# A change to a kernel

A Trainium2 kernel in raw Bass. Each change is traced through the code before it is run; then its result is given, and at the end why.

## The inputs

From the reference program:

~~~python
D_MODEL = 1024
BATCH = 1
SEQ = 1024
DEPTH = 2
CHUNK = 64
N_MIXERS = 2
EPS = 1e-6
A_HEADS = 16
A_HEAD_DIM = 64
A_Q_RANK = 256
A_KV_RANK = 128
IDX_HEADS = 8
IDX_DIM = 64
TOPK_MAX = 256
Q_BLOCK = 128
A_PROJ = A_Q_RANK + A_KV_RANK + IDX_DIM + IDX_HEADS
B_HEAD = 64
B_HEADS = D_MODEL // B_HEAD
DECAY_RANK = 64
AAA_RANK = 64
GATE_RANK = 128
GN_EPS = 64e-5
D_FF = 2816
CONV_W = 3
N_A = (DEPTH + 1) // 2
N_B = DEPTH // 2
kernel_name = 'hybrid_dsa_rwkv7_convffn_adaln'
_drawn_inputs = setup_inputs
def setup_inputs(seed: int = 0) -> dict:
    key = jax.random.key(seed)
    ks = iter(jax.random.split(key, 48))
    f32 = jnp.float32
    D = D_MODEL
    H, dh, C = A_HEADS, A_HEAD_DIM, A_KV_RANK
    def nrm(shape, scale):
        return jax.random.normal(next(ks), shape, f32) * scale
    def gain(shape):
        return 1.0 + nrm(shape, 0.05)
    return {
        'x': nrm((BATCH, SEQ, D), 1.0),
        'c': nrm((BATCH, D), 1.0),
        'ada_w': nrm((DEPTH, D, 6 * D), 0.5 * D ** -0.5),
        'ada_b': nrm((DEPTH, 6 * D), 0.02),
        'norm_mix': gain((DEPTH, D)),
        'norm_ffn': gain((DEPTH, D)),
        'norm_final': gain((D,)),
        'a_w_in': nrm((N_A, D, A_PROJ), D ** -0.5),
        'a_q_norm': gain((N_A, A_Q_RANK)),
        'a_kv_norm': gain((N_A, C)),
        'a_kidx_g': gain((N_A, IDX_DIM)),
        'a_kidx_b': nrm((N_A, IDX_DIM), 0.02),
        'a_w_uq': nrm((N_A, A_Q_RANK, H * dh), A_Q_RANK ** -0.5),
        'a_w_qi': nrm((N_A, A_Q_RANK, IDX_HEADS * IDX_DIM), A_Q_RANK ** -0.5),
        'a_w_uk': nrm((N_A, H, C, dh), C ** -0.5),
        'a_w_uv': nrm((N_A, H, C, dh), C ** -0.5),
        'a_w_o': nrm((N_A, H * dh, D), (H * dh) ** -0.5),
        'b_mu': jax.random.uniform(next(ks), (N_B, 6, D), f32),
        'b_w_r': nrm((N_B, D, D), D ** -0.5),
        'b_w_k': nrm((N_B, D, D), D ** -0.5),
        'b_w_v': nrm((N_B, D, D), D ** -0.5),
        'b_w_o': nrm((N_B, D, D), D ** -0.5),
        'b_w0': nrm((N_B, D), 0.5),
        'b_w1': nrm((N_B, D, DECAY_RANK), D ** -0.5),
        'b_w2': nrm((N_B, DECAY_RANK, D), 0.5 * DECAY_RANK ** -0.5),
        'b_a0': nrm((N_B, D), 0.1),
        'b_a1': nrm((N_B, D, AAA_RANK), D ** -0.5),
        'b_a2': nrm((N_B, AAA_RANK, D), 0.5 * AAA_RANK ** -0.5),
        'b_g1': nrm((N_B, D, GATE_RANK), D ** -0.5),
        'b_g2': nrm((N_B, GATE_RANK, D), GATE_RANK ** -0.5),
        'b_k_k': 0.85 + nrm((N_B, D), 0.05),
        'b_k_a': gain((N_B, D)),
        'b_r_k': nrm((N_B, B_HEADS, B_HEAD), 0.1),
        'b_gn_g': gain((N_B, D)),
        'b_gn_b': nrm((N_B, D), 0.02),
        'f_w_up': nrm((DEPTH, D, 2 * D_FF), D ** -0.5),
        'f_conv_w': nrm((DEPTH, CONV_W, 2 * D_FF), 0.6),
        'f_conv_b': nrm((DEPTH, 2 * D_FF), 0.02),
        'f_w_down': nrm((DEPTH, D_FF, D), D_FF ** -0.5),
    }
def setup_inputs(seed=0):
    import zlib
    import numpy as np
    out = dict(_drawn_inputs(seed))
    spreads = {}
    factors = {'a_q_norm': 2.908,
     'a_kv_norm': 6.264,
     'a_kidx_b': 5.265,
     'b_w1': 4.368,
     'b_w2': 4.084,
     'b_a0': 5.909,
     'b_k_k': 200.0,
     'b_k_a': 5.175,
     'b_gn_g': 27.645,
     'b_gn_b': 38.073,
     'f_conv_b': 6.689,
     'norm_ffn': 4.375}
    for name, (base, spread) in spreads.items():
        noise = np.random.default_rng([zlib.crc32(name.encode()), seed]).standard_normal(out[name].shape)
        drawn = base * np.exp(spread * noise) if base else spread * noise
        out[name] = __import__('jax').numpy.asarray(drawn.astype(out[name].dtype))
    for name, factor in factors.items():
        out[name] = (out[name] * factor).astype(out[name].dtype)
    return out
~~~

## The kernel

This version passes the check below. Parts that the changes do not touch are left out, as marked.

~~~python
from collections import namedtuple
from contextlib import ExitStack
import concourse.bass as bass
from concourse import mybir
F32 = mybir.dt.float32
F32R = mybir.dt.float32r
U8 = mybir.dt.uint8
I32 = mybir.dt.int32
I16 = mybir.dt.int16
BF16 = mybir.dt.bfloat16
ACT = mybir.ActivationFunctionType
ALU = mybir.AluOpType
# ... lines 13 to 18 left out
HALF = 512
NH = S // HALF
PAIRS = KT
# ... lines 22 to 24 left out
A_HEADS, A_DH = 16, 64
# ... lines 26 to 59 left out
def alloc(k, stack):
    nc = k.nc
    k.sb = lambda name, shape, dt=F32: stack.enter_context(nc.sbuf_tensor(name, shape, dt))
    k.sem = lambda name: stack.enter_context(nc.semaphore(name))
# ... lines 64 to 70 left out
    k.ps = [stack.enter_context(nc.psum_tensor(f"ps{i}", [P, S], F32)) for i in range(4)]
# ... lines 72 to 75 left out
    k.w_landed = [k.sem(f"w_landed{i}") for i in range(2)]
# ... lines 77 to 103 left out
def split_block(k, pool, s, kts, b, hi0):
    for n, tiles in enumerate((slice(0, kts // 2), slice(kts // 2, kts))):
# ... lines 106 to 111 left out
def stream_loop(k, trips, blocks, extra=None):
    b0, landed0, hi0, count = k.blocks, list(k.landed), k.hi_extra, len(blocks)
    def load(sp, i):
        for n, (source, kts) in enumerate(blocks):
# ... lines 116 to 118 left out
            sp.dma_start(k.w_raw[n % 2][:, 0:kts, :], source(i)).then_inc(k.w_landed[n % 2], 16)
    def split(pool, i):
        for n, (_, kts) in enumerate(blocks):
            s, b = n % 2, i * count + (b0 + n)
            pool.wait_ge(k.w_landed[s], i * (8 * count) + (landed0[s] + 16 * (n // 2) + 16))
# ... lines 124 to 146 left out
def stream_pieces(k, blocks):
# ... lines 148 to 152 left out
    def sp_part(sp):
        for n, pieces in enumerate(blocks):
            sp.wait_ge(k.w_split, b0 + n + 1)
            for c0, c1, src in pieces:
                sp.dma_start(k.w_raw[n % 2][:, :, c0:c1], src).then_inc(k.w_landed[n % 2], 16)
    def pool_part(pool):
        for n in range(len(blocks)):
            pool.wait_ge(k.w_landed[n % 2], waits[n])
# ... lines 161 to 174 left out
def setup_stage(k, a):
# ... lines 176 to 188 left out
    front = NormFront(k, [t[:, :] for t in nsq], k.ps[0][:, HALF:HALF + TT])
# ... lines 190 to 237 left out
    def pe_part(pe):
# ... lines 239 to 247 left out
        for g in range(2 * KT):
# ... lines 249 to 251 left out
            out = k.ps[1 + bank // 2][:, (bank % 2) * HALF:(bank % 2 + 1) * HALF]
# ... lines 253 to 265 left out
    def act_part(act):
# ... lines 267 to 286 left out
        for g in range(0, 2 * KT, 2):
            bank = g % 6
            act.wait_ge(x_t, g + 1)
            act.activation(k.h[:, g // 2, 0:HALF], k.ps[1 + bank // 2][:, (bank % 2) * HALF:(bank % 2 + 1) * HALF],
                           ACT.Copy).then_inc(x_act, 1)
# ... lines 292 to 295 left out
    def dve_part(dve):
# ... lines 297 to 299 left out
        for g in range(1, 2 * KT, 2):
            bank = g % 6
            dve.wait_ge(x_t, g + 1)
            dve.tensor_copy(k.h[:, g // 2, HALF:S], k.ps[1 + bank // 2][:, (bank % 2) * HALF:(bank % 2 + 1) * HALF]
# ... lines 304 to 372 left out
def norm_stage(k, gain, layer=None, which=None, hi=None, lo=None, plain=None, keep=None, t=None):
# ... lines 374 to 410 left out
    def dve_part(dve):
# ... lines 412 to 428 left out
        for half in range(halves):
            cols = slice(half * (S // halves), (half + 1) * (S // halves))
            for kt in range(KT):
# ... lines 432 to 437 left out
                out = t[kt % 2][:, :] if modulated else plain(kt)[:, cols]
                dve.scalar_tensor_tensor(out=out, in0=k.h[:, kt, cols], scalar=scale[:, kt:kt + 1], in1=bcast[:, cols],
# ... lines 440 to 447 left out
def ffn_stage(k, a, layer):
# ... lines 449 to 465 left out
        before = 3 * k.stages
# ... lines 467 to 529 left out
    def pe_up(pe, T, O, b, first=False, mod=None):
        if first:
# ... lines 532 to 534 left out
            for kt in range(KT):
                pe.wait_ge(k.nm["lo"], norm0 + kt + 1)
                for n in range(2):
                    wait_split(k, pe, b + n, kt)
                    for half in range(NH):
                        cols = slice(half * HALF, (half + 1) * HALF)
                        last = passes3(pe, k.ps[n][:, cols], k.w_hi[n][:, kt, :], k.w_lo[n][:, kt, :],
                                       hn_hi[:, kt, cols], hn_lo[:, kt, cols], kt == 0, kt == KT - 1)
                    if kt == KT - 1:
                        last.then_inc(k.w_used, 1)
        for n in range(2 if first else 0, UPS):
# ... lines 546 to 553 left out
            for kt in range(KT):
                wait_split(k, pe, b + n, kt)
                for half in range(NH):
                    cols = slice(half * HALF, (half + 1) * HALF)
                    last = passes3(pe, k.ps[n][:, cols], k.w_hi[n % 2][:, kt, :], k.w_lo[n % 2][:, kt, :],
                                   hn_hi[:, kt, cols], hn_lo[:, kt, cols], kt == 0, kt == KT - 1)
            last.then_inc(k.w_used, 1)
    def pe_down(pe, T, O, b, q, T_up=None):
        for m in range(KT):
# ... lines 563 to 568 left out
            for kt in range(FF_TILES):
                wait_split(k, pe, b + m, kt, FF_TILES)
                for half in range(NH):
                    cols = slice(half * HALF, (half + 1) * HALF)
                    last = passes3(pe, k.ps[m % banks][:, cols], k.w_hi[m % 2][:, kt, :], k.w_lo[m % 2][:, kt, :],
                                   g_hi[:, q * FF_TILES + kt, cols], g_lo[:, q * FF_TILES + kt, cols],
# ... lines 575 to 594 left out
    def act_up(act, i, q, T, b, slot):
        col = lambda base, s: k.pc[:, bass.ds(i * (2 * FF_TILES) + (q * FF_TILES + s + base), 1)]
        for s in range(FF_TILES):
            for wi in range(2):
                block_done(k, act, b + (2 * s + wi))
                act.wait_ge(f["g_free"], T + (s + 1))
                act.activation(u[wi][:, 2:S + 2], k.ps[2 * s + wi][:, :], ACT.Copy).then_inc(f["u_copy"], 1)
# ... lines 602 to 606 left out
            act.activation(g_hi[:, slot * FF_TILES + s, :], c[1][:, :], ACT.Copy).then_inc(f["g_hi"], 1)
# ... lines 608 to 626 left out
    def dve_down(dve, b, last=False):
# ... lines 628 to 670 left out
        dve_down(dve, b2, last=True)
    front = NormFront(k, [t[:, 0:S] for t in u], k.ps[3][:, HALF:HALF + TT], sg[:, :])
# ... lines 673 to 676 left out
def split_tiles(k, name, src, hi, lo, landed=None):
    hi_done, lo_done = k.sem(name + "_hi_done"), k.sem(name + "_lo_done")
    def act_part(act):
        for kt in range(KT):
            if landed:
                act.wait_ge(landed[kt], 16)
            act.activation(hi[:, kt, :], src[:, kt, :], ACT.Copy).then_inc(hi_done, 1)
# ... lines 684 to 691 left out
def project_residual(k, name, w, nsq, x_hi, x_lo, x_ready, gate_col):
    b0 = stream_loop(k, None, [(lambda i, m=m: w[:, :, m * P:(m + 1) * P], KT) for m in range(KT)])
    resid = k.sem(name + "_resid")
    front = NormFront(k, [nsq[:, i, :] for i in range(2)], k.ps[3][:, HALF:HALF + TT], nsq[:, 2, :])
    def pe_part(pe):
        for m in range(KT):
            if m >= 3:
                pe.wait_ge(resid, m - 2)
            for kt in range(KT):
# ... lines 701 to 703 left out
                for n in range(NH):
                    cols = slice(n * HALF, (n + 1) * HALF)
                    last = passes3(pe, k.ps[m % 3][:, cols], k.w_hi[m % 2][:, kt, :], k.w_lo[m % 2][:, kt, :],
                                   x_hi[:, kt, cols], x_lo[:, kt, cols], kt == 0, kt == KT - 1)
# ... lines 708 to 723 left out
def dsa_stage(k, a):
# ... lines 725 to 727 left out
    before = 3 * k.stages
# ... lines 729 to 745 left out
    ckv_t = r1[:, 0:S]
    w_uk = r1[:, S:2 * S].rearrange("p (h d) -> p h d", d=A_DH)
# ... lines 748 to 750 left out
    rel1 = [r1[:, 5 * S + i * HALF:5 * S + (i + 1) * HALF] for i in range(2)]
    qi1 = r1[:, 6 * S:8 * S].rearrange("p (m q) -> p m q", q=HALF)
# ... lines 753 to 755 left out
    rel2 = [[x[b][e][:, HALF:S] for e in range(2)] for b in range(2)]
    qi2 = [lat[:, c:c + 2 * P] for c in (0, 2 * P, 4 * P, S)]
    rbc = lat[:, S + 2 * P:S + 6 * P]
    equal = lat[:, 2 * S:2 * S + HALF].bitcast(BF16)
    rank = lat[:, 2 * S + HALF:3 * S].bitcast(I16)
# ... lines 761 to 772 left out
    k_t = sb(scratch, "k_t", [P, PAIRS, S])
# ... lines 774 to 783 left out
    sem = {n: sems.enter_context(nc.semaphore("d_" + n)) for n in (
        "w_landed", "spilled", "kidx_low",
# ... lines 786 to 788 left out
        "qi_ps", "qi_sb", "pre_ps", "pre_sb",
# ... lines 790 to 798 left out
    def hs(h):
        return slice(64 * h, 64 * h + 64)
    def bank(i):
        return k.ps[i // 2][:, (i % 2) * HALF:(i % 2 + 1) * HALF]
# ... lines 803 to 807 left out
    BATCHES = ((2, 3, 4, 5), (6, 7))
    BITS = 32
    SIGNED = (5,)
    COMMON = 20
    SEARCHES = (((2, 3, 4), 5, 0, BITS), ((6, 7), None, 0, COMMON), ((6,), None, COMMON, BITS), ((7,), None, COMMON, BITS))
# ... lines 813 to 816 left out
    def signs_at(i, r):
        return r if i == 0 else BITS
# ... lines 819 to 822 left out
    def units(batch):
        return [(s, c, min(c + HALF, keys(s))) for s in batch for c in range(0, keys(s), HALF)]
    U1, U2 = units(BATCHES[0]), units(BATCHES[1])
    NU2 = len(U2)
    def sp_part(sp):
        sp.wait_ge(k.stage_done, before)
        for dst, src in ((w_uq, a.a_w_uq[0].rearrange("(t p) n -> p t n", p=P)),
                         (w_qi, a.a_w_qi[0].rearrange("(t p) n -> p t n", p=P)),
                         (w_uv.rearrange("p (h d) -> p h d", d=A_DH), a.a_w_uv[0].rearrange("h c d -> c h d")),
                         (w_uk, a.a_w_uk[0].rearrange("h c d -> c h d"))):
            sp.dma_start(dst, src).then_inc(sem["w_landed"], 16)
# ... lines 834 to 851 left out
    def pe_prep(pe):
        def block(m, kt):
            wait_split(k, pe, b0 + m, kt)
            for n in range(NH):
                cols = slice(n * HALF, (n + 1) * HALF)
                last = passes3(pe, k.ps[m][:, cols], k.w_hi[m % 2][:, kt, :], k.w_lo[m % 2][:, kt, :],
                               hn_hi[:, kt, cols], hn_lo[:, kt, cols], kt == 0, kt == KT - 1)
# ... lines 859 to 869 left out
        for n in range(NH):
            cols = slice(n * HALF, (n + 1) * HALF)
            last = pe.matmul(k.ps[2][0:64, cols], cmat[:, :], kidx[0:64, cols], start=True, stop=True)
# ... lines 873 to 898 left out
    def act_prep(act):
        for m, dst in enumerate((q_lat[:, 0, :], q_lat[:, 1, :], ckv_t, kidx[:, :])):
            block_done(k, act, b0 + m)
            act.activation(dst, k.ps[m][:, :], ACT.Copy).then_inc(sem["evac"], 1)
# ... lines 903 to 910 left out
    def dve_prep(dve):
# ... lines 912 to 939 left out
        for m, (dst, gain) in enumerate(((q_lat[:, 0, :], PCOL["a_q_norm"]), (q_lat[:, 1, :], PCOL["a_q_norm"] + 1),
                                         (ckv_t, PCOL["a_kv_norm"]))):
# ... lines 942 to 957 left out
    def chunk0(A, e=0):
# ... lines 959 to 963 left out
    def qk_pe(pe, A):
        s, m = A // PAIRS, A % PAIRS
        qs = slice(s * P, (s + 1) * P)
        if A == 0:
            pe.wait_ge(sem["pre_sb"], 3 * PAIRS)
        pe.wait_ge(sem["x_min"], 2 * A)
        for c in range(0, keys(s), HALF):
            e = min(c + HALF, keys(s))
            for h in range(2):
                last = pe.matmul(k.ps[h][:, c:e], o_t[hs(h), m, qs], k_t[hs(h), m, c:e], start=True, stop=True)
        last.then_inc(sem["qk_ps"], 1)
    def transposes_pe(pe, A):
        nb = blocks(A)
        for e in range(2):
            pe.wait_ge(sem["x_exp"], 2 * A + e + 1)
            for j in range(chunks(A)):
                c = chunk0(A, e) + j
                if c >= 2:
                    pe.wait_ge(sem["t_sb"], c - 1)
                for i, t in enumerate(range(4 * j, min(4 * j + 4, nb))):
                    last = pe.transpose(bank(4 + c % 2)[:, i * P:(i + 1) * P], x[A % 2][e][:, t * P:(t + 1) * P],
                                        k.ident[:, :])
                last.then_inc(sem["t_ps"], 1)
    def values_pe(pe, A):
        m, nb = A % PAIRS, blocks(A)
        pe.wait_ge(sem["t_sb"], chunks_end(A))
        if A % 4 == 0 and A:
            pe.wait_ge(sem["o_sb"], A // 4)
        for t in range(nb):
            for e in range(2):
                last = pe.matmul(bank(6)[hs(e), (A % 4) * P:(A % 4 + 1) * P], v[:, t, (2 * m + e) * A_DH:(2 * m + e + 1) * A_DH],
                                 p_t[A % 2][e][:, t, :], start=t == 0, stop=t == nb - 1)
        last.then_inc(sem["pv"], 1)
    def sums_pe(pe, g):
        c = sum_chunk(g)
        pe.wait_ge(sem["rsum"], g + 1)
        pe.wait_ge(sem["t_sb"], c - 1)
        for i in range(4):
            for e in range(2):
                h = 8 * (g % 2) + 2 * i + e
                last = pe.matmul(bank(4 + c % 2)[hs(e), i * P:(i + 1) * P], small[:, 2, h:h + 1].to_broadcast([P, 64]),
                                 k.ident[:, :], start=True, stop=True)
        last.then_inc(sem["t_ps"], 1)
    def index2_pe(pe, p):
        s, c0, c1 = U2[p // 4]
        if p == 0:
            pe.wait_ge(sem["qi_sb"], 8)
        else:
            pe.wait_ge(sem["relu2"], 2 * p)
        q0 = (s - BATCHES[1][0]) * P
        for e in range(2):
            last = pe.matmul(bank(1 + 2 * e)[:, 0:c1 - c0], qi2[p % 4][hs(e), q0:q0 + P], kidx[hs(e), c0:c1],
                             start=True, stop=True)
        last.then_inc(sem["x2_ps"], 1)
    def weigh2_pe(pe, p):
        s, c0, c1 = U2[p // 4]
        pe.wait_ge(sem["relu2"], 2 * p + 2)
        pe.wait_ge(sem["diag"], IDX_HEADS * (s - BATCHES[1][0]) + 2 * (p % 4) + 2)
        if p % 4 == 0 and p:
            pe.wait_ge(sem["y_sb"], p // 4)
        for e in range(2):
            j = 2 * (p % 4) + e
# ... lines 1026 to 1031 stand in the diff
                last = pe.matmul(bank(m), w_qi[:, t, m * P:(m + 1) * P], q_lat[:, t, 2 * P:6 * P], start=t == 0, stop=t == 1)
            last.then_inc(sem["qi_ps"], 1)
        pe.wait_ge(sem["kidx_low"], 16)
        n = 0
        for s, c0, c1 in U1:
            q0 = (s - BATCHES[0][0]) * P
            for j in range(4):
                if n < 2:
                    pe.wait_ge(sem["qi_sb"], 4)
                else:
                    pe.wait_ge(sem["relu1"], 2 * n - 2)
                for e in range(2):
                    last = pe.matmul(bank(2 * (n % 2) + e)[:, 0:c1 - c0], qi1[hs(e), j, q0:q0 + P], kidx[hs(e), c0:c1],
# ... lines 1045 to 1054 stand in the diff
                cols = slice(c * HALF, (c + 1) * HALF)
                if o < PAIRS:
                    last = pe.matmul(out[:, cols], w_uk[:, 2 * m:2 * m + 2, :].rearrange("p h d -> p (h d)"), ckv_t[:, cols],
                                     start=True, stop=True)
                elif o < 2 * PAIRS:
                    last = pe.matmul(out[:, cols], ckv_t[:, m * P:(m + 1) * P], w_uv[:, cols], start=True, stop=True)
                else:
                    for t in range(2):
                        last = pe.matmul(out[:, cols], w_uq[:, t, m * P:(m + 1) * P], q_lat[:, t, cols],
                                         start=t == 0, stop=t == 1)
            last.then_inc(sem["pre_ps"], 1)
        pe.wait_ge(sem["relu1"], 2 * n)
        for m in range(4):
            for t in range(2):
                last = pe.matmul(bank(m)[:, 0:2 * P], w_qi[:, t, m * P:(m + 1) * P], q_lat[:, t, 6 * P:8 * P],
                                 start=t == 0, stop=t == 1)
            last.then_inc(sem["qi_ps"], 1)
        for A in range(NP + 2):
            if A == 0:
                pe.wait_ge(sem["qi_sb"], 8)
            if A < NP:
                qk_pe(pe, A)
            if 0 <= A - 1 < NP:
                transposes_pe(pe, A - 1)
            if A >= 2:
                values_pe(pe, A - 2)
            if A % 4 == 0 and A:
                sums_pe(pe, A // 4 - 1)
            if A < 4 * NU2:
                index2_pe(pe, A)
            if 0 <= A - 1 < 4 * NU2:
                weigh2_pe(pe, A - 1)
    def transposes_act(act, A):
        for e in range(2):
            for j in range(chunks(A)):
                c, t0, t1 = chunk0(A, e) + j, 4 * j, min(4 * j + 4, blocks(A))
                act.wait_ge(sem["t_ps"], c + 1)
                if A >= 2:
                    act.wait_ge(sem["pv"], A - 1)
                act.activation(p_t[A % 2][e][:, t0:t1, :].rearrange("p t q -> p (t q)"),
                               bank(4 + c % 2)[:, 0:(t1 - t0) * P], ACT.Copy).then_inc(sem["t_sb"], 1)
    def sums_act(act, g):
        c = sum_chunk(g)
        act.wait_ge(sem["t_ps"], c + 1)
        if g:
            act.wait_ge(sem["o_sb"], g)
        act.activation(rbc, bank(4 + c % 2), ACT.Copy).then_inc(sem["t_sb"], 1)
    def exp_act(act, A):
        n = keys(A // PAIRS)
        for e in range(2):
            h = 2 * (A % PAIRS) + e
            act.wait_ge(sem["x_min"], 2 * A + e + 1)
            act.activation(x[A % 2][e][:, 0:n], x[A % 2][e][:, 0:n], ACT.Exp, bias=small[:, 0, h:h + 1], scale=-1.0,
                           accum_out=small[:, 1, h:h + 1]).then_inc(sem["x_exp"], 1)
    def act_attention(act):
        act.wait_ge(sem["iota"], 1)
        act.activation(edge[:, :], edge[:, :], ACT.Abs).then_inc(sem["edge"], 1)
        for m in range(4):
            act.wait_ge(sem["qi_ps"], m + 1)
            act.activation(qi1[:, m, :], bank(m), ACT.Copy).then_inc(sem["qi_sb"], 1)
        r = 0
        for s, c0, c1 in U1:
            for j in range(IDX_HEADS):
                n, e = r // 2, r % 2
                act.wait_ge(sem["x1_ps"], n + 1)
                if r >= 2:
                    act.wait_ge(sem["acc1"], r - 1)
# ... lines 1122 to 1128 stand in the diff
                act.wait_ge(sem["spilled"], 16 * KT)
            if o < PAIRS:
                act.activation(k_t[:, m, :], src[:, :], ACT.Copy).then_inc(sem["pre_sb"], 1)
            elif o < 2 * PAIRS:
                act.activation(v[:, m, :], src[:, :], ACT.Copy).then_inc(sem["pre_sb"], 1)
            else:
                if o == 2 * PAIRS:
# ... lines 1136 to 1142 stand in the diff
            act.activation(qi2[m], bank(m)[:, 0:2 * P], ACT.Copy).then_inc(sem["qi_sb"], 1)
        for A in range(NP + 2):
            if 0 <= A - 1 < NP:
                transposes_act(act, A - 1)
            if A < BITS - EARLY:
                sign_act(act, 0, EARLY + A)
            if A < NP:
                exp_act(act, A)
            if A % 4 == 0 and A:
                sums_act(act, A // 4 - 1)
            if A < 4 * NU2:
                s, c0, c1 = U2[A // 4]
                for e in range(2):
                    act.wait_ge(sem["x2_ps"], A + 1)
                    if A >= 2:
                        act.wait_ge(sem["y_ps"], A - 1)
                    act.activation(rel2[A % 2][e][:, 0:c1 - c0], bank(1 + 2 * e)[:, 0:c1 - c0], ACT.Relu
                                   ).then_inc(sem["relu2"], 1)
            if 4 <= A <= 4 * NU2 and A % 4 == 0:
                s, c0, c1 = U2[A // 4 - 1]
                act.wait_ge(sem["y_ps"], A)
                act.activation(dist_of(s, c0, c1), bank(7)[:, 0:c1 - c0], ACT.Copy).then_inc(sem["y_sb"], 1)
        act.wait_ge(sem["pv"], NP)
        for m in range(KT):
            act.dma_start(k.h[:, m, :], spill[m, :, :]).then_inc(h_back[m], 16)
    def search_begin(dve, b):
        if b:
            dve.wait_ge(sem["y_sb"], NU2)
        else:
            dve.wait_ge(sem["acc1"], IDX_HEADS * len(U1))
        for s in BATCHES[b]:
            dve.memset(dist_of(s)[0:CHUNK, keys(s) - CHUNK:keys(s)], INADMISSIBLE).then_inc(sem["init"], 1)
        if b == 0:
            dve.memset(cand[:, :], 0).then_inc(sem["init"], 1)
    def searched(eng, i, r):
        if r:
            eng.wait_ge(sem["cand"], step_of(i, r))
        else:
            eng.wait_ge(sem["init"], (5, 7)[i])
    def sign_act(act, i, r):
        s = SEARCHES[i][1]
        searched(act, i, r)
        act.activation(signs[:, 0:keys(s)], dist_of(s), ACT.Sign, bias=word_of(s).bitcast(F32), scale=-1.0,
                       accum_out=count[:, s - 2:s - 1]).then_inc(sem["sign"], 1)
    def look(dve, i, r):
        searched(dve, i, r)
        for j, s in enumerate(SEARCHES[i][0]):
            n = counts_at(i, r) + j
            if n >= 2:
                dve.wait_ge(sem["count"], n - 1)
            dve.tensor_scalar(junk[n % 2][:, 0:keys(s)], dist_of(s), word_of(s).bitcast(F32), None, ALU.is_ge, ALU.add,
                              accum_out=count[:, s - 2:s - 1]).then_inc(sem["count"], 1)
    def settle(dve, i, r):
        own, signed, first, last = SEARCHES[i]
        cols = slice(own[0] - 2, own[-1] - 1)
        bit = float(1 << (BITS - 1 - r)) if r else -1.0
        dve.wait_ge(sem["count"], counts_at(i, r) + len(own))
        dve.tensor_scalar(flip[:, cols], count[:, cols], TOPK - 0.5, bit, ALU.is_lt, ALU.mult).then_inc(sem["flip"], 1)
        if signed is not None:
            one = slice(signed - 2, signed - 1)
            dve.wait_ge(sem["sign"], signs_at(i, r) + 1)
            dve.tensor_scalar(flip[:, one], count[:, one], keys(signed) - 2 * TOPK + 1.5, bit, ALU.is_gt, ALU.mult
                              ).then_inc(sem["flip"], 1)
            cols = slice(min(cols.start, one.start), max(cols.stop, one.stop))
        dve.wait_ge(sem["flip"], flips_at(i, r) + (1 if signed is None else 2))
        dve.scalar_tensor_tensor(out=cand[:, cols], in0=flip[:, cols], scalar=(1 << (BITS - 1 - r)) >> 1, in1=cand[:, cols],
                                 op0=ALU.bitwise_xor, op1=ALU.bitwise_xor).then_inc(sem["cand"], 1)
    def above_dve(dve, s, n):
        dve.tensor_scalar(junk[0][:, 0:keys(s)], dist_of(s), word_of(s).bitcast(F32), None, ALU.is_gt, ALU.add,
                          accum_out=above[:, s - 2:s - 1]).then_inc(sem["above"], 1)
        dve.wait_ge(sem["above"], n)
    def next_word(dve, s):
        n0 = 10 * SIGNED.index(s)
        w, key = lambda c: word[:, c:c + 1], word_of(s)
        dve.tensor_scalar(tied[:, :], above[:, s - 2:s - 1], TOPK - 0.5, None, ALU.is_ge).then_inc(sem["next"], 1)
        dve.tensor_scalar(w(0), key, BITS - 1, 1, ALU.arith_shift_right, ALU.bitwise_or).then_inc(sem["next"], 1)
        dve.tensor_scalar(w(1), key, 65535, None, ALU.bitwise_and).then_inc(sem["next"], 1)
        dve.tensor_scalar(w(2), key, 16, None, ALU.arith_shift_right).then_inc(sem["next"], 1)
        dve.wait_ge(sem["next"], n0 + 4)
        dve.tensor_tensor(w(3), w(1), w(0), ALU.add).then_inc(sem["next"], 1)
        dve.wait_ge(sem["next"], n0 + 5)
        dve.tensor_scalar(w(4), w(3), 16, None, ALU.arith_shift_right).then_inc(sem["next"], 1)
        dve.wait_ge(sem["next"], n0 + 6)
        dve.tensor_tensor(w(5), w(2), w(4), ALU.add).then_inc(sem["next"], 1)
        dve.wait_ge(sem["next"], n0 + 7)
        dve.tensor_scalar(w(0), w(5), 16, None, ALU.logical_shift_left).then_inc(sem["next"], 1)
        dve.wait_ge(sem["next"], n0 + 8)
        dve.scalar_tensor_tensor(out=w(1), in0=w(3), scalar=65535, in1=w(0), op0=ALU.bitwise_and, op1=ALU.bitwise_or
                                 ).then_inc(sem["next"], 1)
        dve.wait_ge(sem["next"], n0 + 9)
        dve.copy_predicated(key, tied[:, :], w(1)).then_inc(sem["next"], 1)
    def search_end(dve, s):
        m, n, d, kth = s - 2, keys(s), dist_of(s), word_of(s).bitcast(F32)
        aboves = m + sum(s > t for t in SIGNED)
        dve.wait_ge(sem["cand"], step_of({6: 2, 7: 3}.get(s, 0), BITS))
        if m:
            dve.wait_ge(sem["masked"], m)
        above_dve(dve, s, aboves + 1)
        if s in SIGNED:
            next_word(dve, s)
            dve.wait_ge(sem["next"], 10 * SIGNED.index(s) + 10)
            above_dve(dve, s, aboves + 2)
        dve.tensor_scalar(equal[:, 0:n], d, kth, None, ALU.is_equal).then_inc(sem["equal"], 1)
        dve.wait_ge(sem["equal"], m + 1)
        dve.tensor_tensor_scan(rank[:, 0:n], equal[:, 0:n], equal[:, 0:n], above[:, m:m + 1], ALU.add, ALU.max
                               ).then_inc(sem["rank"], 1)
        dve.wait_ge(sem["rank"], m + 1)
        dve.scalar_tensor_tensor(out=equal[:, 0:n], in0=rank[:, 0:n], scalar=float(TOPK), in1=equal[:, 0:n],
                                 op0=ALU.is_gt, op1=ALU.mult).then_inc(sem["beyond"], 1)
        dve.wait_ge(sem["beyond"], m + 1)
        dve.scalar_tensor_tensor(out=equal[:, 0:n], in0=d, scalar=kth, in1=equal[:, 0:n],
                                 op0=ALU.is_lt, op1=ALU.add).then_inc(sem["below"], 1)
# ... lines 1255 to 1261 stand in the diff
            return 0, EARLY + A
        if SECOND <= A < ALONE:
            return 1, A - SECOND
        return None
    def rounds_alone(A):
        if ALONE <= A < LAST - 2:
            at = lambda n: COMMON + (BITS - COMMON) * (n - ALONE) // (LAST - 2 - ALONE)
            return 2, range(at(A), at(A + 1))
        if LAST <= A < LAST + 6:
            at = lambda n: COMMON + (BITS - COMMON) * (n - LAST) // 6
# ... lines 1272 to 1278 stand in the diff
            dve.tensor_copy(dist_of(s), edge_of(s)).then_inc(sem["near"], 1)
            dve.wait_ge(sem["near"], 2 * s + 1)
            dve.memset(dist_of(s)[0:CHUNK, keys(s) - CHUNK:keys(s)], UNSELECTED).then_inc(sem["near"], 1)
        r = 0
        for s, c0, c1 in U1:
            for j in range(IDX_HEADS):
                dve.wait_ge(sem["relu1"], r + 1)
                part, col = dist_of(s, c0, c1), wi[:, s, j:j + 1]
                if j == 0:
                    dve.tensor_scalar(part, rel1[0][:, 0:c1 - c0], col, None, ALU.mult).then_inc(sem["acc1"], 1)
                else:
                    dve.wait_ge(sem["acc1"], r)
                    dve.scalar_tensor_tensor(out=part, in0=rel1[j % 2][:, 0:c1 - c0], scalar=col, in1=part,
                                             op0=ALU.mult, op1=ALU.add).then_inc(sem["acc1"], 1)
                r += 1
        search_begin(dve, 0)
        for i in range(EARLY):
            look(dve, 0, i)
            settle(dve, 0, i)
        def scale_out(g):
            s, m0 = g // 2, 4 * (g % 2)
            dve.wait_ge(sem["t_sb"], sum_chunk(g) + 1)
            dve.wait_ge(sem["pv"], 4 * g + 4)
            dve.tensor_tensor(o_t[:, m0:m0 + 4, s * P:(s + 1) * P], bank(6).rearrange("p (m q) -> p m q", q=P),
                              rbc.rearrange("p (m q) -> p m q", q=P), ALU.mult).then_inc(sem["o_sb"], 1)
        def sums_dve(g):
            h = 8 * (g % 2)
            dve.wait_ge(sem["x_exp"], 8 * g + 8)
            dve.reciprocal(small[:, 2, h:h + 8], small[:, 1, h:h + 8]).then_inc(sem["rsum"], 1)
        for A in range(NP):
            s = A // PAIRS
            n = keys(s)
            if A and round_with(A - 1) is not None:
                settle(dve, *round_with(A - 1))
            if A % 4 == 2 and A > 4:
                scale_out(A // 4 - 1)
            dve.wait_ge(sem["qk_ps"], A + 1)
            if A == 0:
                dve.wait_ge(sem["near"], 4)
            if A >= 2:
                dve.wait_ge(sem["t_ps"], chunks_end(A - 2))
            if s >= 2:
                dve.wait_ge(sem["masked"], s - 1)
            for e in range(2):
                h = 2 * (A % PAIRS) + e
                dve.tensor_tensor_reduce(x[A % 2][e][:, 0:n], k.ps[e][:, 0:n], dist_of(s), slope(h), -TAKEN,
                                         ALU.add, ALU.min, small[:, 0, h:h + 1]).then_inc(sem["x_min"], 1)
            if A % 4 == 0 and A:
                sums_dve(A // 4 - 1)
            if A == SECOND:
                search_begin(dve, 1)
            if round_with(A) is not None:
                look(dve, *round_with(A))
            i, alone = rounds_alone(A)
            for r in alone:
                look(dve, i, r)
                settle(dve, i, r)
            for m in masked_in(A):
                search_end(dve, m)
        sums_dve(GROUPS - 1)
        scale_out(GROUPS - 1)
    def pool_attention(pool):
        pool.wait_ge(k.stage_done, prep_done)
        pool.iota(edge[:, :], [[-1, S]], base=S - P, channel_multiplier=1, allow_small_or_imprecise_dtypes=True
                  ).then_inc(sem["iota"], 1)
        for i, s in enumerate(BATCHES[1]):
            if i:
                pool.wait_ge(sem["y_ps"], 8)
            for j in range(IDX_HEADS):
                pool.tensor_scalar(diag[:, j, :], k.ident[:, :], wi[:, s, j:j + 1], 1.0, ALU.mult, ALU.mult
                                   ).then_inc(sem["diag"], 1)
    k.parts["pool"].append(pool_attention)
    k.parts["pe"].append(pe_attention)
    k.parts["act"].append(act_attention)
    k.parts["dve"].append(dve_attention)
    stage_end(k)
    def clear(dve):
        for s in list(sem.values()) + m_landed:
            dve.sem_clear(s)
    k.parts["dve"].append(clear)
    late_mods(k, a, r1, lat, 1, lambda dve, m: dve.wait_ge(h_back[m], 16), o_t, o_hi, o_lo)
    stage_end(k)
    sems.close()
def late_mods(k, a, room, nsq, w0, ready, x, x_hi, x_lo):
    ROWS, COUNT, PER = 6, (4 - w0) * KT, 4
    w_o = a.a_w_o[0].rearrange("(k p) n -> p k n", p=P)
    landed = [k.sem(f"dm_landed{i}") for i in range(ROWS)]
    acc_done, summed, done, resid = (k.sem("dm_" + n) for n in ("acc", "sum", "done", "resid"))
    rows = [room[:, i * D:(i + 1) * D] for i in range(ROWS)]
    acc = [room[:, (ROWS + i) * D:(ROWS + i + 1) * D] for i in range(2)]
    front = NormFront(k, [nsq[:, 0:S], nsq[:, S:2 * S]], k.ps[3][:, HALF:HALF + TT], nsq[:, 2 * S:3 * S])
    b0 = stream_loop(k, None, [(lambda i, m=m: w_o[:, :, m * P:(m + 1) * P], KT) for m in range(KT)])
    def load(act, n):
        if n >= ROWS:
            act.wait_ge(acc_done, n - ROWS + 1)
        w, kt = w0 + n // KT, n % KT
        act.dma_start(rows[n % ROWS], a.ada_w[0, kt * P:(kt + 1) * P, (2 + w) * D:(3 + w) * D]).then_inc(landed[n % ROWS], 16)
    def act_first(act):
        for n in range(ROWS):
            load(act, n)
    def act_rest(act):
        for m in range(KT):
            act.wait_ge(resid, m + 1)
            front.act(act, m)
            for n in range(PER * m, PER * (m + 1)):
                if n + ROWS < COUNT:
                    load(act, n + ROWS)
    def pe_mod(pe, w):
        pe.wait_ge(acc_done, KT * (w + 1))
        for m in range(KT):
            last = pe.matmul(k.ps[3][:, KT * w + m:KT * w + m + 1], acc[w % 2][:, m * P:(m + 1) * P], k.ones[:, 0:1],
                             start=True, stop=True)
        last.then_inc(summed, 1)
    def pe_part(pe):
        for m in range(KT):
            if m >= 3:
                pe.wait_ge(resid, m - 2)
            for kt in range(KT):
# ... lines 1397 to 1399 left out
                for n in range(NH):
                    cols = slice(n * HALF, (n + 1) * HALF)
                    last = passes3(pe, k.ps[m % 3][:, cols], k.w_hi[m % 2][:, kt, :], k.w_lo[m % 2][:, kt, :],
                                   x_hi[:, kt, cols], x_lo[:, kt, cols], kt == 0, kt == KT - 1)
# ... lines 1404 to 1440 left out
def rwkv_project(k, a, scr, pool_const, pieces):
# ... lines 1442 to 1444 left out
    sem = {n: k.sem("rp_" + n) for n in ("const", "t", "x", "hi", "lo", "hid", "w2", "half", "free", "sec", "ev")}
    RING = 4
    stored = [k.sem(f"rp_stored{i}") for i in range(2)]
    before = 3 * k.stages
# ... lines 1449 to 1471 left out
    def halves(n):
        return slice(n * (KT // 2), (n + 1) * (KT // 2))
    def sp_part(sp):
        sp.wait_ge(k.w_split, b0 + 1)
        sp.dma_start(k.w_raw[0][:, :, 0:64], v(a.b_w1)).then_inc(k.w_landed[0], 16)
        sp.dma_start(k.w_raw[0][:, :, 64:P], v(a.b_a1)).then_inc(k.w_landed[0], 16)
        sp.wait_ge(k.w_split, b0 + 2)
        sp.dma_start(k.w_raw[1][:, :, :], v(a.b_g1)).then_inc(k.w_landed[1], 16)
# ... lines 1480 to 1483 left out
        for j in range(R0, NPAIR):
            w, i = (a.b_w_r, a.b_w_k, a.b_w_v)[(j - R0) // (KT // 2)], (j - R0) % (KT // 2)
            for s in range(2):
                m = 2 * i + s
                sp.wait_ge(k.w_split, b0 + (4 + 2 * s if j == R0 else 2 * j + s + 1))
                sp.dma_start(k.w_raw[s][:, :, :], v(w)[:, :, m * P:(m + 1) * P]).then_inc(k.w_landed[s], 16)
# ... lines 1490 to 1533 left out
    def pool_part(pool):
        for j in range(2):
            pool.wait_ge(k.w_landed[j], landed0[j] + (16 if j else 32))
# ... lines 1537 to 1539 left out
        for j in range(R0, NPAIR):
            for s in range(2):
                pool.wait_ge(k.w_landed[s], landed0[s] + (16 if s else 32) + 16 * (j - R0) + 16)
# ... lines 1543 to 1547 left out
    def mixed_act(act, n):
# ... lines 1549 to 1551 left out
        act.activation(x[n % 3][:, :], hn[:, n % KT, 1:S + 1], ACT.Copy, scale=omu[:, c:c + 1]).then_inc(sem["t"], 1)
    def hi_act(act, n):
# ... lines 1554 to 1559 left out
        act.activation(x_hi[:, n % KT, 1:S + 1], x[n % 3][:, :], ACT.Copy).then_inc(sem["hi"], 1)
# ... lines 1561 to 1583 left out
    def low_rank_pe(pe, j):
        for kt in range(KT):
# ... lines 1586 to 1589 left out
            for s in range(2):
                for n in range(NH):
                    c0 = n * HALF + 1 - s
                    last = passes3(pe, k.ps[j][:, n * HALF:(n + 1) * HALF], k.w_hi[s][:, kt, :], k.w_lo[s][:, kt, :],
                                   x_hi[:, kt, c0:c0 + HALF], x_lo[:, kt, c0:c0 + HALF],
# ... lines 1595 to 1605 left out
    def second_pe(pe, o):
# ... lines 1607 to 1611 left out
        if o < KT:
            for n in range(NH):
                cols = slice(n * HALF, (n + 1) * HALF)
                for h in range(2):
                    rows = slice(64 * h, 64 * h + 64)
                    last = pe.matmul(k.ps[h][:, cols], wa2[rows, o * P:(o + 1) * P], wa_h[rows, cols],
                                     start=True, stop=True)
        else:
            for h in range(2):
                m = 2 * (o - KT) + h
                for n in range(NH):
                    cols = slice(n * HALF, (n + 1) * HALF)
                    last = pe.matmul(k.ps[h][:, cols], g2[:, m * P:(m + 1) * P], g_h[:, cols], start=True, stop=True)
# ... lines 1625 to 1627 left out
    def pair_pe(pe, j):
        i, last_of = (j - R0) // (KT // 2), (j - R0) % (KT // 2) == KT // 2 - 1
        for kt in range(KT):
# ... lines 1631 to 1640 left out
            for s in range(2):
# ... lines 1642 to 1645 left out
                for n in range(NH):
                    cols = slice(n * HALF, (n + 1) * HALF)
                    xs = slice(n * HALF + 1, (n + 1) * HALF + 1)
                    last = passes3(pe, k.ps[bank_pair(j)[s]][:, cols], k.w_hi[s][:, kt, :], k.w_lo[s][:, kt, :],
# ... lines 1650 to 1669 left out
    def second_act(act, o, n):
        act.wait_ge(sem["sec"], o + 1)
        for h in range(2):
# ... lines 1673 to 1676 left out
            else:
                act.activation(out, k.ps[h][:, :], ACT.Copy).then_inc(sem["ev"], 1)
# ... lines 1679 to 1681 left out
    def pair_act(act, j, n):
        act.wait_ge(k.w_used, b0 + 2 * j + 4)
        row, i = (R_, K_, V_)[(j - R0) // (KT // 2)], (j - R0) % (KT // 2)
        for s in range(2):
            act.activation(slot_act(act, n + s), k.ps[bank_pair(j)[s]][:, :], ACT.Copy).then_inc(sem["ev"], 1)
        for s in range(2):
            store(act, n + s, row, 2 * i + s, sem["ev"], n + s + 1)
    def act_part(act):
# ... lines 1690 to 1695 left out
        act.activation(wa_h[64:P, :], k.ps[0][64:P, :], ACT.Copy).then_inc(sem["hid"], 1)
# ... lines 1697 to 1732 left out
def rwkv_stage(k, a):
# ... lines 1734 to 1749 left out
    def hs(h):
        return slice(64 * h, 64 * h + 64)
# ... lines 1752 to 1804 left out
    before = 3 * k.stages
# ... lines 1806 to 1816 left out
    k_t = sb("k_t", [P, S])
# ... lines 1818 to 1845 left out
    def bank(i):
        return k.ps[i // 2][:, (i % 2) * HALF:(i % 2 + 1) * HALF]
    def two(i):
        return k.ps[i][:, :].rearrange("p (b c) -> p b c", b=2)
    def at(x):
        return slice(x * C64, (x + 1) * C64)
    sem = {n: k.sem("rc_" + n) for n in (
        "k_ld", "w_ld", "a_ld", "r_ld", "v_ld", "g_ld", "gn_ld", "store", "omka",
        "sq", "km1", "na", "km", "scan", "cump", "exp", "pend", "sum", "max", "rs", "kk",
        "ar1", "kt", "rk", "b", "ar0", "bt", "bon_ps", "bon", "bv",
        "t_ps", "t_sb", "g2_ps", "g2_sb", "g3_ps", "g3_sb", "id_sb", "tb_ps", "tb_sb", "ks_ps", "ks_sb",
        "s0_ps", "sx", "s_ps", "s_sb", "q_ps", "q_sb", "y_ps", "y_sb",
        "s1", "yc", "ysq", "vrs", "gn", "z", "tp", "y")}
    for n in ("z_ps", "z_sb", "u_ps", "u_sb", "l_ps", "l_sb"):
        sem[n] = [k.sem(f"rc_{n}{x}") for x in range(2)]
# ... lines 1861 to 1863 left out
    def halves(i):
        return slice(i * HALF, (i + 1) * HALF)
# ... lines 1866 to 1941 left out
    def pend_act(act, q):
# ... lines 1943 to 1945 left out
        act.activation(p_end[q % 2][:, :].unsqueeze(2),
                       dec[:, :].rearrange("p (c t) -> p c t", t=CHUNK)[:, :, CHUNK - 1:CHUNK], ACT.Copy
# ... lines 1948 to 2007 left out
    def early_pool(pool, q):
# ... lines 2009 to 2013 left out
        pool.tensor_tensor(k_t[:, :], km[:, :], cum[:, :], ALU.mult).then_inc(sem["kt"], 1)
# ... lines 2015 to 2032 left out
    def s1_dve(dve, p, i):
        g = slice(i * BLK, (i + 1) * BLK)
# ... lines 2035 to 2039 left out
    def s2_dve(dve, p, i):
        g = slice(i * BLK, (i + 1) * BLK)
# ... lines 2042 to 2089 left out
    def toks(x, c):
        return slice(x * P + 64 * c, x * P + 64 * c + 64)
# ... lines 2092 to 2095 left out
    def transposes_pe(pe, p, x):
        u, block_x = p % 2, slice(x * P, (x + 1) * P)
# ... lines 2098 to 2108 left out
        for i, src in enumerate((ar[u][:, x, 0, :], b_t[:, block_x], k_t[:, block_x], v_t[:, block_x])):
# ... lines 2110 to 2134 left out
    def key_pe(pe, p, x):
        u, g = p % 2, planes(KEYS, 2)
        if x:
            pe.wait_ge(sem["g3_sb"], BLK * p + x)
        else:
            pe.wait_ge(sem["kt"], p + 1)
            if p:
                pe.wait_ge(sem["sx"], 2 * p)
        for c in range(2):
            for h in range(2):
                pe.matmul(g[hs(c), h, 0:C64], ar[u][hs(h), x, 0, hs(c)], k_t[hs(h), toks(x, c)], start=True, stop=True)
        for c in range(2):
            for h in range(2):
                last = pe.matmul(g[hs(c), h, C64:P], k_t[hs(h), toks(x, c)], ar[u][hs(h), x, 1, hs(c)],
                                 start=True, stop=True)
        last.then_inc(sem["g3_ps"], 1)
# ... lines 2151 to 2248 left out
    def eye_act(act):
        for out in (ul[:, 0, :, :, :], ul[:, 1, :, :, :], z[:, :, :, :]):
            act.activation(out.rearrange("p h x c -> p (h x) c"),
                           id64[:, :].unsqueeze(1).to_broadcast([P, 2 * BLK, C64]), ACT.Copy).then_inc(sem["id_sb"], 1)
    def y_act(act, p):
# ... lines 2254 to 2256 left out
        act.activation(y_n[:, :, :].rearrange("p x (h c) -> p h x c", h=2),
                       two(2).rearrange("p h (x c) -> p h x c", x=BLK), ACT.Copy).then_inc(sem["y_sb"], 1)
    def copies_act(act, p, x):
        n = BLK * p + x
        act.wait_ge(sem["t_ps"], n + 1)
        act.activation(tg[:, x, :, T_A:T_K + 1, :].rearrange("p h i c -> p i h c"),
                       bank(6)[:, 0:3 * P].rearrange("p (i h c) -> p i h c", h=2, c=C64), ACT.Copy
# ... lines 2264 to 2266 left out
        act.activation(v_n[:, x, :], bank(6)[:, 3 * P:4 * P], ACT.Copy).then_inc(sem["t_sb"], 1)
    def levels_act(act, p, lv, h):
        act.wait_ge(sem["u_ps"][h], 5 * p + lv)
        act.activation(ul[:, 0, h, :, :].rearrange("p x c -> p (x c)"), bank(h), ACT.Copy).then_inc(sem["u_sb"][h], 1)
        if lv < LV[-1]:
            act.wait_ge(sem["l_ps"][h], 4 * p + lv)
            act.activation(ul[:, 1, h, :, :].rearrange("p x c -> p (x c)"), bank(2 + h), ACT.Copy
                           ).then_inc(sem["l_sb"][h], 1)
    def tail_act(act, p):
        for i in range(4):
            h, x0 = part_of(i)
            act.wait_ge(sem["tb_ps"], 4 * p + i + 1)
            act.activation(tb[:, x0:x0 + 4, h, :, :], four(TB[i]), ACT.Copy).then_inc(sem["tb_sb"], 1)
# ... lines 2280 to 2332 left out
    def pe_all(pe):
# ... lines 2334 to 2336 left out
        for p in range(PAIRS):
            transposes_pe(pe, p, 0)
            removed_pe(pe, p, 0)
            for x in range(BLK):
                if p:
                    chain_pe(pe, p - 1, 2 * x)
                key_pe(pe, p, x)
# ... lines 2344 to 2508 left out
def out_stage(k, a):
# ... lines 2510 to 2528 left out
    def act_part(act):
        for tt in range(0, TT, 2):
# ... lines 2531 to 2533 left out
            act.activation(row[tt % RING][:, :], k.ps[banks[tt % 3]][:, :], ACT.Copy).then_inc(copied[0], 1)
# ... lines 2535 to 2604 left out
~~~

## The check

Each version is built for the chip and then run in the instruction-level simulator with its race detector on. The run must end, and the outputs must be finite and agree with the reference within bounds. A version can fail by a data race, a semaphore race, a deadlock, NaN or inf, wrong values, a read of memory that it has not written, or a refusal by the build. The simulator fills memory that was never written with NaN and refuses most reads of bytes that still belong to an earlier tile.

## Change 1, to the kernel above

~~~diff
--- before.py
+++ after.py
@@ -1026,6 +1026,21 @@
             last = pe.matmul(bank(7)[:, 0:c1 - c0], diag[:, j, :], rel2[p % 2][e][:, 0:c1 - c0],
                              start=j == 0, stop=j == IDX_HEADS - 1)
         last.then_inc(sem["y_ps"], 1)
+    AHEAD = len(U1)
+    def key_pe(pe, o):
+        out = k.ps[2 + o % 2]
+        if o == 0:
+            pe.wait_ge(sem["w_landed"], 16 * 4)
+        if o >= 2:
+            pe.wait_ge(sem["pre_sb"], o - 1)
+        for c in range(NH):
+            cols = slice(c * HALF, (c + 1) * HALF)
+            last = pe.matmul(out[:, cols], w_uk[:, 2 * o:2 * o + 2, :].rearrange("p h d -> p (h d)"), ckv_t[:, cols],
+                             start=True, stop=True)
+        last.then_inc(sem["pre_ps"], 1)
+    def key_act(act, o):
+        act.wait_ge(sem["pre_ps"], o + 1)
+        act.activation(k_t[:, o, :], k.ps[2 + o % 2][:, :], ACT.Copy).then_inc(sem["pre_sb"], 1)
     def pe_attention(pe):
         for m in range(4):
             for t in range(2):
@@ -1045,10 +1060,10 @@
                                      start=True, stop=True)
                 last.then_inc(sem["x1_ps"], 1)
                 n += 1
-        for o in range(3 * PAIRS):
+                if n % 4 == 0:
+                    key_pe(pe, n // 4 - 1)
+        for o in range(AHEAD, 3 * PAIRS):
             m, out = o % PAIRS, k.ps[2 + o % 2]
-            if o == 0:
-                pe.wait_ge(sem["w_landed"], 16 * 4)
             if o >= 2:
                 pe.wait_ge(sem["pre_sb"], o - 1)
             for c in range(NH):
@@ -1122,7 +1137,10 @@
                 act.activation(rel1[e][:, 0:c1 - c0], bank(2 * (n % 2) + e)[:, 0:c1 - c0], ACT.Relu
                                ).then_inc(sem["relu1"], 1)
                 r += 1
-        for o in range(3 * PAIRS):
+                if r % 8 == 2 and r > 8:
+                    key_act(act, r // 8 - 1)
+        key_act(act, AHEAD - 1)
+        for o in range(AHEAD, 3 * PAIRS):
             m, src = o % PAIRS, k.ps[2 + o % 2]
             act.wait_ge(sem["pre_ps"], o + 1)
             if o == PAIRS:
@@ -1136,7 +1154,7 @@
                     act.wait_ge(sem["scale"], A_HEADS)
                 act.activation(o_t[:, m, :], src[:, :], ACT.Copy, scale=q_scale[:, m:m + 1]).then_inc(sem["pre_sb"], 1)
             for i in range(EARLY):
-                if min(4 * i // 3 + 1, 3 * PAIRS - 1) == o:
+                if min(AHEAD + 4 * i // 3 + 1, 3 * PAIRS - 1) == o:
                     sign_act(act, 0, i)
         for m in range(4):
             act.wait_ge(sem["qi_ps"], 8)
@@ -1255,7 +1273,7 @@
         dve.wait_ge(sem["below"], m + 1)
         dve.scalar_tensor_tensor(out=d, in0=equal[:, 0:n], scalar=UNSELECTED, in1=edge_of(s),
                                  op0=ALU.mult, op1=ALU.add).then_inc(sem["masked"], 1)
-    EARLY = 19
+    EARLY = 16
     SECOND, ALONE, LAST = 2 * PAIRS + 1, 2 * PAIRS + 1 + COMMON, 6 * PAIRS
     def round_with(A):
         if A < BITS - EARLY:
@@ -1272,7 +1290,7 @@
             return 3, range(at(A), at(A + 1))
         return 2, range(0)
     def masked_in(A):
-        return {13: (2,), 14: (3,), 15: (4,), 16: (5,), LAST - 2: (6,), LAST + 6: (7,)}.get(A, ())
+        return {BITS - EARLY: (2, 3), 17: (4,), 18: (5,), LAST - 2: (6,), LAST + 6: (7,)}.get(A, ())
     def dve_attention(dve):
         dve.wait_ge(sem["edge"], 1)
         for s in range(2):
~~~

### Trace

1. The diff, hunk by hunk.
   - PE and ACT helpers: `AHEAD = len(U1)`, `key_pe` and `key_act`. They touch k.ps[2]/k.ps[3] (banks 4 to 7), w_uk, ckv_t, k_t, and semaphores w_landed, pre_ps, pre_sb.
   - pe_attention: `key_pe(pe, n // 4 - 1)` inside the U1 loop; the later loop starts at AHEAD and loses its w_landed wait.
   - act_attention: `key_act` at `r % 8 == 2 and r > 8`, one more after the loop; the later loop starts at AHEAD.
   - ACT sign placement: `min(AHEAD + 4 * i // 3 + 1, 3 * PAIRS - 1)`.
   - `EARLY` goes from 19 to 16.
   - `masked_in`: search_end for s = 2..5 moves from A = 13, 14, 15, 16 to A = BITS - EARLY for (2, 3), 17 for (4,), 18 for (5,).

2. Sizes. S = 1024, HALF = 512, PAIRS = KT = 8 with P = 128. The keys(s) definition is not printed, but taking (s+1)*128 gives 384, 512, 640, 768 for s = 2..5, so units are 1+1+2+2 = 6. U1 has 6 units and AHEAD = 6, with 24 PE pairs n and 48 ACT relus r.

3. Is each key emitted once on both sides? PE: n is incremented before the test, so n = 4, 8, 12, 16, 20, 24 gives o = 0..5. ACT: r = 10, 18, 26, 34, 42 gives o = 0..4, and `key_act(act, AHEAD - 1)` gives 5. The remaining loops run 6..23. pre_ps and pre_sb still end at 24, which is what `pe.wait_ge(sem["pre_sb"], 3 * PAIRS)` expects.

4. Could the interleaved keys collide with the index matmuls in PSUM? Index pairs write `bank(2 * (n % 2) + e)`, banks 0 to 3. Keys write k.ps[2] and k.ps[3], banks 4 to 7, each matmul 512 columns in one bank. Reuse: key_pe(2) writes k.ps[2] after pre_sb >= 1, which key_act(0) supplies. At o = 6 the old-style loop waits pre_sb >= 5, meaning key_act(4) has finished reading k.ps[2]. No overlap remains.

5. Could PE and ACT wait on each other? key_pe(2) follows pair 11 and needs key_act(0), issued after relus r = 0..9, which need x1_ps >= 5. Pair 4 is issued after key_pe(0), which has no pre_sb wait. In the middle, key_act(2) at r = 26 needs pre_ps >= 3, posted after pair 11, while relus up to r = 25 need pair 12, issued after key_pe(2). At the end, key_pe(5) waits pre_sb >= 4, from key_act(3) at r = 34, while key_act(5) follows all 48 relus. The order advances.

6. The w_landed wait removed from the loop: `key_pe` with o == 0 carries `pe.wait_ge(sem["w_landed"], 16 * 4)` ahead of the first w_uk read, and later reads follow on the same queue. Operands are unchanged in dtype and shape. r1 regions are separate: ckv_t 0:S, w_uk S:2S, rel1 5S:6S, qi1 6S:8S. The k_t writes are moved earlier within attention, where the printed DVE and ACT work writes dist, qi1 and rel1; the allocation lines under k_t are left out.

7. Are all 16 early signs issued by ACT? i = 0 gives o = 7, i = 3 gives 11, i = 12 gives 23, and i = 13..15 clamp to 23, in order. All o values lie in 6..23. Rounds 16..31 come from `if A < BITS - EARLY` with A = 0..15. DVE does rounds 0..15 before its pair loop, then `return 0, EARLY + A` for A = 0..15. Each sign waits on cand from the preceding settle, and settle waits on sign of its own round. Counts agree. The next search starts at SECOND = 17, so A = 16 has no round.

8. When does the first batch finish? Round 31 is looked at in A = 15 and settled at the top of A = 16, because round_with(15) is not None. search_end reads `word_of(s)` after cand reaches its final step, so A = 16 is the first iteration whose end may hold search_end(2). The new dictionary indeed has key BITS - EARLY = 16.

9. Who needs the mask, and when? In the DVE loop, before the reduce that reads `dist_of(s)`, stand `if s >= 2:` and `dve.wait_ge(sem["masked"], s - 1)`, with s = A // PAIRS. For A = 0..15, s is 0 or 1 and no wait is issued. For A = 16, s = 2 and the wait is masked >= 1.

10. What has raised masked by then? Its only printed increment is the last instruction of search_end, on DVE. search_end runs from `for m in masked_in(A): search_end(dve, m)`, the final lines of the iteration body. In iterations 0..15 masked_in returns (), as the keys are 16, 17, 18, 46 and 54. At the wait in A = 16 the value is therefore 0.

11. Can the wait be satisfied from elsewhere? The two search_end calls of A = 16 stand behind the waiting instruction on the same DVE queue, after the two tensor_tensor_reduce lines. The Trainium skill describes each engine's own instruction stream and VectorE's queue as strict FIFO, so they cannot overtake it. No ACT, PE or Pool code printed increments masked. In the earlier version search_end(2) stood at A = 13, giving masked = 3 by A = 16, so the same wait passed.

12. Consequences: x_min stops at 32. ACT's exp_act(16) waits x_min >= 33, and PE's qk_pe(17) waits x_min >= 34. Transposes and values for pair 16 never become ready. All three engines stall. The later masks (4 at 17, 5 at 18) precede A = 32 and would not stall alone.

13. Weighing. Key interleaving, PSUM reuse and the sign schedule close. The self-wait of DVE at A = 16 depends on no timing and occurs on every schedule, before any output is produced. The forecast is a hang with DVE waiting on masked >= 1 that its own later instruction would supply.

Verdict before the run: it deadlocks (chance of passing: 3 in 100).

### Result

The version deadlocked.

~~~text
DeadlockException: Deadlock detected!
simulate(): machine quiescent with 24 timeline(s) still parked — deadlock:
  core 0 I-1043: parked on SemWait { wait: SyncWait { sync_type: semaphore, id: 105, ant_name: Some("w_used"), wait_mode: sem_ge_imm, wait_value: Some(7), wait_reg: None }, receive_overhead_ns: 35 }
  core 0 I-178: parked on SemWait { wait: SyncWait { sync_type: semaphore, id: 104, ant_name: Some("w_split"), wait_mode: sem_ge_imm, wait_value: Some(9), wait_reg: None }, receive_overhead_ns: 0 }
  core 0 I-18874: parked on SemWait { wait: SyncWait { sync_type: semaphore, id: 188, ant_name: Some("d_x_min"), wait_mode: sem_ge_imm, wait_value: Some(33), wait_reg: None }, receive_overhead_ns: 8 }
  core 0 I-22347: parked on SemWait { wait: SyncWait { sync_type: semaphore, id: 186, ant_name: Some("d_masked"), wait_mode: sem_ge_imm, wait_value: Some(1), wait_reg: None }, receive_overhead_ns: 7 }
[cut]
~~~

## Trying a fix

Steps 9 to 11 found it: d_masked >= 1 is DVE's own wait at A = 16, and d_x_min >= 33 is ACT's exp_act(16). search_end(2) must precede A = 16; EARLY = 17 settles round 31 at A = 15, with BITS - EARLY following.

~~~diff
--- before.py
+++ after.py
@@ -1274,5 +1274,5 @@
         dve.scalar_tensor_tensor(out=d, in0=equal[:, 0:n], scalar=UNSELECTED, in1=edge_of(s),
                                  op0=ALU.mult, op1=ALU.add).then_inc(sem["masked"], 1)
-    EARLY = 16
+    EARLY = 17
     SECOND, ALONE, LAST = 2 * PAIRS + 1, 2 * PAIRS + 1 + COMMON, 6 * PAIRS
     def round_with(A):
@@ -1291,5 +1291,5 @@
         return 2, range(0)
     def masked_in(A):
-        return {BITS - EARLY: (2, 3), 17: (4,), 18: (5,), LAST - 2: (6,), LAST + 6: (7,)}.get(A, ())
+        return {BITS - EARLY: (2, 3), 16: (4, 5), LAST - 2: (6,), LAST + 6: (7,)}.get(A, ())
     def dve_attention(dve):
         dve.wait_ge(sem["edge"], 1)
~~~

Masked reaches 2 in A = 15 and 4 in A = 16. Signs 13 to 16 all fall at o = 23, still in order. Moving (4, 5) to 16 also keeps above_dve's write of junk[0] ahead of the second search; at 17 it would follow look(1, 0), whose writes of junk nothing had yet awaited. The left-out allocations remain the risk: k_t is written earlier than before, and a tensor under it would race. Chance of passing: 83 in 100.

The patched version passed the check.

The run confirms that the wait at A = 16 now passes and that the key interleaving holds in the simulator; the patched version was not run on a chip. The patch cures the fault and gives up one of the three rounds moved into the pair loop. "must precede A = 16" is too strong: search_end(2) could also stand in A = 16, between the settle and the wait. Moving masks 4 and 5 was never tested alone, so the junk[0] hazard is unproven.

## Why change 1 failed

The rule is from the code, namely the producer behind its own waiter, plus the Trainium skill's account of VectorE as a strict FIFO: a wait cannot be met by an increment that only a later instruction of the same queue gives. The kernel before the change had s = 2 masked at A = 13, three iterations ahead of the first reduce that needs it. A chip would hang too.

The trace in hindsight. The forecast was right, and by the real cause. Steps 8 to 10 decided it, and step 11 closed the escape. Step 2 assumed the unprinted `keys(s)`, and step 6 left open the allocation around `k_t`; neither carries the verdict. Step 12 is right that PE stalls but names a wait that PE does not reach: in iteration A = 16 `sums_pe(pe, 3)` waits for rsum >= 4, which `sums_dve(3)` would give behind DVE's masked wait, so by the code PE stops there, before qk_pe(17). The patched version keeps the key interleaving, so its run settles for the simulator the doubts of steps 3 to 6. The sign placement there runs with 17 early rounds; 16 without the hang was not run.

To carry over. When a change moves work between a prologue and a loop, compute the iteration in which each result is now produced and compare it with the first iteration that waits for it. If both fall in the same iteration on one in-order queue, check which line comes first.
